# Attention phase: modulation column sums moved to PSUM bank 7, and the retention decay work rescheduled in the first layer

A Trainium2 kernel in raw Bass, reviewed for correctness before it was run.

## The reference

~~~python
import jax, jax.numpy as jnp
from jax import lax
import numpy as np
D_MODEL = 1024
BATCH = 1
SEQ = 512
DEPTH = 2
GRID_W = 64
CTX_LEN = 256
HEAD_DIM = 64
GROUP_W = D_MODEL // 4
A_HEADS = GROUP_W // HEAD_DIM
A_KV = A_HEADS // 2
B_HEADS = GROUP_W // HEAD_DIM
B_KV = B_HEADS // 2
F_CH = 64
F_GROUPS = GROUP_W // F_CH
R_HEADS = GROUP_W // HEAD_DIM
MIX_W = 4 * GROUP_W
Q_BLOCK = 128
WINDOW = 128
RET_CHUNK = 128
ROPE_THETA = 10000.0
FF_DIM = -(-8 * D_MODEL // (3 * 256)) * 256
ALPHA = (2.0 * DEPTH) ** 0.25
BETA = (8.0 * DEPTH) ** -0.25
NORM_EPS = 1e-6
NEG_INF = -1e30
F32 = jnp.float32
SPLITS = (A_HEADS * HEAD_DIM, A_KV * HEAD_DIM, A_KV * HEAD_DIM,
          B_HEADS * HEAD_DIM, B_KV * HEAD_DIM, B_KV * HEAD_DIM,
          F_GROUPS * F_CH,
          GROUP_W, GROUP_W, GROUP_W, GROUP_W)
SPLIT_IDX = tuple(int(i) for i in np.cumsum(SPLITS)[:-1])
IN_W = sum(SPLITS)
kernel_name = 'hybrid_parallel_group_dit_block'
def layer_norm(x, w=None, b=None):
    xf = x.astype(F32)
    mu = jnp.mean(xf, -1, keepdims=True)
    var = jnp.mean(jnp.square(xf - mu), -1, keepdims=True)
    y = (xf - mu) * lax.rsqrt(var + NORM_EPS)
    if w is not None:
        y = y * w.astype(F32) + b.astype(F32)
    return y.astype(x.dtype)
def rms_norm(x, w):
    xf = x.astype(F32)
    y = xf * lax.rsqrt(jnp.mean(jnp.square(xf), -1, keepdims=True) + NORM_EPS) * w.astype(F32)
    return y.astype(x.dtype)
def modulate(x, shift, scale):
    return layer_norm(x) * (1.0 + scale) + shift
def post_norm(x, y, w, b):
    return layer_norm(ALPHA * x + y, w, b)
def heads(t):
    return t.reshape(t.shape[:-1] + (t.shape[-1] // HEAD_DIM, HEAD_DIM))
def group_q(q, n_kv):
    return q.reshape(q.shape[:2] + (n_kv, q.shape[2] // n_kv, q.shape[3]))
def rope_tables(pos, n_freq):
    inv = ROPE_THETA ** (-jnp.arange(n_freq, dtype=F32) / n_freq)
    ang = pos[:, None] * inv[None, :]
    return jnp.cos(ang), jnp.sin(ang)
def rotate(x, cos, sin):
    f = cos.shape[-1]
    c = cos[None, :, None, :].astype(x.dtype)
    s = sin[None, :, None, :].astype(x.dtype)
    x1, x2 = x[..., :f], x[..., f:]
    return jnp.concatenate([x1 * c - x2 * s, x2 * c + x1 * s], -1)
def rope_2d(x, tab):
    cos_r, sin_r, cos_c, sin_c = tab
    h = x.shape[-1] // 2
    return jnp.concatenate([rotate(x[..., :h], cos_r, sin_r), rotate(x[..., h:], cos_c, sin_c)], -1)
def gqa_attend(q, k, v, sink):
    s = jnp.einsum('bqkgd,bskd->bkgqs', q, k).astype(F32) * (q.shape[-1] ** -0.5)
    if sink is not None:
        snk = jnp.broadcast_to(sink.astype(F32)[None, :, :, None, None], s.shape[:-1] + (1,))
        p = jax.nn.softmax(jnp.concatenate([s, snk], -1), axis=-1)[..., :-1]
    else:
        p = jax.nn.softmax(s, axis=-1)
    o = jnp.einsum('bkgqs,bskd->bqkgd', p.astype(v.dtype), v)
    return o.reshape(o.shape[:2] + (-1,))
def global_attention(q, k, v):
    B, S, KV, G, d = q.shape
    nb = S // Q_BLOCK
    qb = jnp.moveaxis(q.reshape(B, nb, Q_BLOCK, KV, G, d), 1, 0)
    o = lax.map(lambda blk: gqa_attend(blk, k, v, None), qb)
    return jnp.moveaxis(o, 0, 1).reshape(B, S, -1)
def window_attention(q, k, v, k_c, v_c, sink):
    B, S, KV, G, d = q.shape
    nb = S // Q_BLOCK
    w3 = 3 * Q_BLOCK
    lc = k_c.shape[1]
    qb = q.reshape(B, nb, Q_BLOCK, KV, G, d)
    def band(t):
        tp = jnp.pad(t, ((0, 0), (Q_BLOCK, Q_BLOCK), (0, 0), (0, 0))).reshape(B, nb + 2, Q_BLOCK, KV, d)
        return jnp.concatenate([tp[:, :-2], tp[:, 1:-1], tp[:, 2:]], axis=2)
    kw, vw = band(k), band(v)
    scale = d ** -0.5
    s_loc = jnp.einsum('bnqkgd,bnskd->bnkgqs', qb, kw).astype(F32) * scale
    blk = jnp.arange(nb, dtype=jnp.int32)[:, None]
    qpos = blk * Q_BLOCK + jnp.arange(Q_BLOCK, dtype=jnp.int32)[None, :]
    kpos = (blk - 1) * Q_BLOCK + jnp.arange(w3, dtype=jnp.int32)[None, :]
    kp = kpos[:, None, :]
    valid = (jnp.abs(kp - qpos[:, :, None]) <= WINDOW) & (kp >= 0) & (kp < S)
    s_loc = jnp.where(valid[None, :, None, None], s_loc, NEG_INF)
    s_ctx = jnp.einsum('bnqkgd,bskd->bnkgqs', qb, k_c).astype(F32) * scale
    s_snk = jnp.broadcast_to(sink.astype(F32)[None, None, :, :, None, None], s_loc.shape[:-1] + (1,))
    p = jax.nn.softmax(jnp.concatenate([s_loc, s_ctx, s_snk], -1), axis=-1)
    p_loc = p[..., :w3].astype(v.dtype)
    p_ctx = p[..., w3:w3 + lc].astype(v.dtype)
    o = (jnp.einsum('bnkgqs,bnskd->bnqkgd', p_loc, vw)
         + jnp.einsum('bnkgqs,bskd->bnqkgd', p_ctx, v_c))
    return o.reshape(B, S, -1)
def fourier_mix(u, f_mix):
    B, L, _ = u.shape
    ug = u.astype(F32).reshape(B, L, F_GROUPS, F_CH)
    z = jnp.fft.fft2(ug, axes=(1, 3), norm='ortho').real.astype(u.dtype)
    return jnp.einsum('blgc,gce->blge', z, f_mix).reshape(B, L, -1)
def retention_scan(q, k, v, log_g, state0):
    Bn, L, H, _ = q.shape
    n = L // RET_CHUNK
    def chunks(t):
        return t.reshape(Bn, n, RET_CHUNK, H, t.shape[-1]).transpose(1, 0, 3, 2, 4)
    idx = jnp.arange(RET_CHUNK, dtype=F32)
    diff = idx[:, None] - idx[None, :]
    decay_in = jnp.where(diff >= 0, jnp.exp(log_g[:, None, None] * jnp.maximum(diff, 0.0)), 0.0)
    xi = jnp.exp(log_g[:, None] * (idx + 1.0))[None, :, :, None]
    zeta = jnp.exp(log_g[:, None] * (RET_CHUNK - 1.0 - idx))[None, :, :, None]
    g_chunk = jnp.exp(log_g * RET_CHUNK)[None, :, None, None]
    def step(state, blk):
        qi, ki, vi = blk
        inner = jnp.einsum('bhqd,bhsd->bhqs', qi, ki) * decay_in
        o = jnp.einsum('bhqs,bhsv->bhqv', inner, vi) + jnp.einsum('bhqd,bhdv->bhqv', qi, state) * xi
        state = state * g_chunk + jnp.einsum('bhsd,bhsv->bhdv', ki * zeta, vi)
        return state, o
    state, o = lax.scan(step, state0, (chunks(q), chunks(k), chunks(v)))
    return o.transpose(1, 0, 3, 2, 4).reshape(Bn, L, H, v.shape[-1]), state
def retention_state(k, v, log_g):
    L = k.shape[1]
    w = jnp.exp(log_g[:, None] * (L - 1.0 - jnp.arange(L, dtype=F32))[None, :])
    return jnp.einsum('blhd,blhv,hl->bhdv', k, v, w)
def bidir_retention(ql, kl, vl, qc, kc, vc, log_g, need_ctx):
    Bn, _, H, dk = ql.shape
    zeros = jnp.zeros((Bn, H, dk, vl.shape[-1]), F32)
    o_l = 0.0
    o_c = 0.0
    for direction in range(2):
        f = (lambda t: t[:, ::-1]) if direction == 1 else (lambda t: t)
        lg = log_g[direction]
        if need_ctx:
            oc, s_ctx = retention_scan(f(qc), f(kc), f(vc), lg, zeros)
            o_c = o_c + f(oc)
        else:
            s_ctx = retention_state(f(kc), f(vc), lg)
        ol, _ = retention_scan(f(ql), f(kl), f(vl), lg, s_ctx)
        o_l = o_l + f(ol)
    return o_l, (o_c if need_ctx else None)
def retention_out(o, g, gn_w):
    mu = jnp.mean(o, -1, keepdims=True)
    var = jnp.mean(jnp.square(o - mu), -1, keepdims=True)
    on = ((o - mu) * lax.rsqrt(var + NORM_EPS)).reshape(o.shape[:2] + (-1,)) * gn_w.astype(F32)
    return (jax.nn.silu(g.astype(F32)) * on).astype(g.dtype)
def swiglu(h, w_gu, w_dn):
    g, u = jnp.split(h @ w_gu, 2, axis=-1)
    return (jax.nn.silu(g) * u) @ w_dn
def mixer(hl, hc, w_in, a_qn, a_kn, b_sink, f_mix, r_decay, r_gn, w_out, grid_tab, seq_tab, need_ctx):
    pl = jnp.split(hl @ w_in, SPLIT_IDX, axis=-1)
    pc = jnp.split(hc @ w_in, SPLIT_IDX, axis=-1)
    qa = rope_2d(rms_norm(heads(pl[0]), a_qn), grid_tab)
    ka = rope_2d(rms_norm(heads(pl[1]), a_kn), grid_tab)
    ka_c = rms_norm(heads(pc[1]), a_kn)
    va, va_c = heads(pl[2]), heads(pc[2])
    a_l = global_attention(group_q(qa, A_KV), jnp.concatenate([ka, ka_c], 1), jnp.concatenate([va, va_c], 1))
    sink = b_sink.reshape(B_KV, B_HEADS // B_KV)
    qb = rope_2d(heads(pl[3]), grid_tab)
    kb = rope_2d(heads(pl[4]), grid_tab)
    kb_c, vb, vb_c = heads(pc[4]), heads(pl[5]), heads(pc[5])
    b_l = window_attention(group_q(qb, B_KV), kb, vb, kb_c, vb_c, sink)
    f_l = fourier_mix(pl[6], f_mix)
    log_g = jax.nn.log_sigmoid(r_decay.astype(F32))
    cos_t, sin_t = seq_tab
    kscale = HEAD_DIM ** -0.5
    qr = rotate(heads(pl[7]), cos_t, sin_t).astype(F32)
    kr = rotate(heads(pl[8]), cos_t, sin_t).astype(F32) * kscale
    o_l, o_c = bidir_retention(qr, kr, heads(pl[9]).astype(F32),
                               heads(pc[7]).astype(F32), heads(pc[8]).astype(F32) * kscale,
                               heads(pc[9]).astype(F32), log_g, need_ctx)
    r_l = retention_out(o_l, pl[10], r_gn)
    y_l = jnp.concatenate([a_l, b_l, f_l, r_l], -1) @ w_out
    if not need_ctx:
        return y_l, None
    a_c = gqa_attend(group_q(rms_norm(heads(pc[0]), a_qn), A_KV), ka_c, va_c, None)
    b_c = gqa_attend(group_q(heads(pc[3]), B_KV), kb_c, vb_c, sink)
    f_c = fourier_mix(pc[6], f_mix)
    r_c = retention_out(o_c, pc[10], r_gn)
    y_c = jnp.concatenate([a_c, b_c, f_c, r_c], -1) @ w_out
    return y_l, y_c
def setup_inputs(seed: int = 0) -> dict:
    key = jax.random.key(seed)
    ks = jax.random.split(key, 20)
    D = D_MODEL
    def nrm(k, shape, s):
        return jax.random.normal(k, shape, F32) * s
    gamma0 = 1.0 - 2.0 ** (-5.0 - jnp.arange(R_HEADS, dtype=F32))
    decay_logit = jnp.log(gamma0 / (1.0 - gamma0))
    return {
        'x': nrm(ks[0], (BATCH, SEQ, D), 1.0),
        'c': nrm(ks[1], (BATCH, D), 1.0),
        'ctx': nrm(ks[2], (BATCH, CTX_LEN, D), 1.0),
        'c_ctx': nrm(ks[3], (D,), 1.0),
        'w_mod': nrm(ks[4], (DEPTH, D, 6 * D), 0.5 * D ** -0.5),
        'b_mod': nrm(ks[5], (DEPTH, 6 * D), 0.02),
        'w_in': nrm(ks[6], (DEPTH, D, IN_W), D ** -0.5),
        'a_q_norm': 1.0 + nrm(ks[7], (DEPTH, HEAD_DIM), 0.02),
        'a_k_norm': 1.0 + nrm(ks[8], (DEPTH, HEAD_DIM), 0.02),
        'b_sink': nrm(ks[9], (DEPTH, B_HEADS), 0.5),
        'f_mix': nrm(ks[10], (DEPTH, F_GROUPS, F_CH, F_CH), F_CH ** -0.5),
        'r_decay': decay_logit[None, None, :] + nrm(ks[11], (DEPTH, 2, R_HEADS), 0.05),
        'r_gn_w': 1.0 + nrm(ks[12], (DEPTH, GROUP_W), 0.02),
        'w_out': nrm(ks[13], (DEPTH, MIX_W, D), BETA * MIX_W ** -0.5),
        'ln1_w': 1.0 + nrm(ks[14], (DEPTH, D), 0.02),
        'ln1_b': nrm(ks[15], (DEPTH, D), 0.02),
        'w_gate_up': nrm(ks[16], (DEPTH, D, 2 * FF_DIM), D ** -0.5),
        'w_down': nrm(ks[17], (DEPTH, FF_DIM, D), BETA * FF_DIM ** -0.5),
        'ln2_w': 1.0 + nrm(ks[18], (DEPTH, D), 0.02),
        'ln2_b': nrm(ks[19], (DEPTH, D), 0.02),
    }
def reference(x, c, ctx, c_ctx, w_mod, b_mod, w_in, a_q_norm, a_k_norm, b_sink, f_mix, r_decay,
              r_gn_w, w_out, ln1_w, ln1_b, w_gate_up, w_down, ln2_w, ln2_b):
    S = x.shape[1]
    rows = S // GRID_W
    t = jnp.arange(rows * GRID_W, dtype=jnp.int32)
    row = (t // GRID_W).astype(F32)
    col = (t % GRID_W).astype(F32)
    axis_freq = HEAD_DIM // 4
    grid_tab = rope_tables(row, axis_freq) + rope_tables(col, axis_freq)
    seq_tab = rope_tables(t.astype(F32), HEAD_DIM // 2)
    for layer in range(DEPTH):
        need_ctx = layer < DEPTH - 1
        mod_l = jax.nn.silu(c) @ w_mod[layer] + b_mod[layer]
        sh1, sc1, g1, sh2, sc2, g2 = [m[:, None, :] for m in jnp.split(mod_l, 6, axis=-1)]
        mod_c = jax.nn.silu(c_ctx) @ w_mod[layer] + b_mod[layer]
        csh1, csc1, cg1, csh2, csc2, cg2 = jnp.split(mod_c, 6, axis=-1)
        y_l, y_c = mixer(modulate(x, sh1, sc1), modulate(ctx, csh1, csc1), w_in[layer],
                         a_q_norm[layer], a_k_norm[layer], b_sink[layer], f_mix[layer], r_decay[layer],
                         r_gn_w[layer], w_out[layer], grid_tab, seq_tab, need_ctx)
        x = post_norm(x, g1 * y_l, ln1_w[layer], ln1_b[layer])
        x = post_norm(x, g2 * swiglu(modulate(x, sh2, sc2), w_gate_up[layer], w_down[layer]),
                      ln2_w[layer], ln2_b[layer])
        if need_ctx:
            ctx = post_norm(ctx, cg1 * y_c, ln1_w[layer], ln1_b[layer])
            ctx = post_norm(ctx, cg2 * swiglu(modulate(ctx, csh2, csc2), w_gate_up[layer], w_down[layer]),
                            ln2_w[layer], ln2_b[layer])
    return x
_drawn_inputs = setup_inputs
def setup_inputs(seed=0):
    import zlib
    import numpy as np
    out = dict(_drawn_inputs(seed))
    spreads = {}
    factors = {'ctx': 3.921,
     'c_ctx': 2.954,
     'b_mod': 5.306,
     'a_q_norm': 33.922,
     'a_k_norm': 29.09,
     'b_sink': 25.64,
     'r_gn_w': 51.831}
    for name, (base, spread) in spreads.items():
        noise = np.random.default_rng([zlib.crc32(name.encode()), seed]).standard_normal(out[name].shape)
        drawn = base * np.exp(spread * noise) if base else spread * noise
        out[name] = __import__('jax').numpy.asarray(drawn.astype(out[name].dtype))
    for name, factor in factors.items():
        out[name] = (out[name] * factor).astype(out[name].dtype)
    return out
~~~

## The kernel before

This version passed the check below.

Parts that the change does not touch are left out, as marked.

~~~python
from contextlib import ExitStack
import numpy as np
import concourse.bass as bass
from concourse import mybir
ALU = mybir.AluOpType
ACT = mybir.ActivationFunctionType
F32 = mybir.dt.float32
R32 = mybir.dt.float32r
AX = mybir.AxisListType.X
P = 128
D = 1024
DEPTH = 2
CTX, SEQ = 256, 512
TOK = CTX + SEQ
NT = TOK // P
CT = CTX // P
HD = 64
FF = 2816
FC = FF // P
HALF = FC // 2
KC = D // P
GRID_W = 64
ALPHA = (2.0 * DEPTH) ** 0.25
EPS = 1e-6
NEG = -1e30
RING = 8
LAT = list(range(CT, NT))
ALL = list(range(NT))
LATENT_FIRST = LAT + ALL[0:CT]
SEGMENTS = {"win": [4] * 9, "modB": [0] * 8, "modG": [0] * 4, "wout": [4] * 4,
            "gu0": [4] * HALF, "dn0": [4, 4, 3, 3, 4, 4], "gu1": [4] * HALF, "dn1": [4, 4, 3, 4, 4, 3]}
KEPT = (3, 8)
NORM_SPOT = {(0, 1): (4, 5, 7), (0, 2): (3, 5, 6), (1, 1): (1,)}
MOD_BLOCKS = {"modA": [0, 1, 2, 3], "modB": [6, 7, 8, 9], "modG": [4, 5], "modC": [10, 11]}
START_TILES = [2, 3, 0, 4, 1, 5]
# ... lines 36 to 57 left out
FFN_MODS = {(0, 0): [(1, "modA", 0), (0, "modC", 0), (1, "modA", 1), (0, "modC", 1)],
# ... lines 59 to 63 left out
def ffn_plan():
    when, unit = {}, 0
    for half, items in FFN_MODS.items():
        total = sum(4 * 2 * streams_of(item) for item in items)
        spent, when[half] = 0, [[] for _ in range(HALF)]
        for n, item in enumerate(items):
            for part in range(4):
                when[half][spent * (HALF - 2) // total].append((unit, n, item, part))
                spent += 2 * streams_of(item)
                unit += 1
    return when
FFN_WHEN = ffn_plan()
# ... lines 76 to 107 left out
def build(nc, x, c, ctx_in, c_ctx, w_mod, b_mod, w_in, a_q_norm, a_k_norm, b_sink, f_mix, r_decay,
# ... lines 109 to 111 left out
    with stack:
# ... lines 113 to 120 left out
        X = place("resid", [P, NT, D])
        act_hi = place("act_hi", [P, KC, TOK], R32)
        HI_END = at[0]
        act_lo = place("act_lo", [P, KC, TOK], R32)
        LO_END = at[0]
        fill_acc = place("fill_acc", [P, 2, 512], offset=LO_END - 12288)
        g_mat = place("g_mat", [P, 2, 256], offset=LO_END - 4096)
        stage = place("stage", [P, 2, 2048])
        RING_AT = at[0]
        ring_hi = place("ring_hi", [P, RING, 512], R32)
        ring_lo = place("ring_lo", [P, RING, 512], R32)
        PR = at[0]
        at[0] += 62720
        BR = at[0]
# ... lines 135 to 202 left out
        c_pairs = place("c_pairs", [P, 2 * KC + 32])
        pick_row = place("pick_row", [P, 2])
        mod_col = place("mod_col", [P, 4, KC, 2])
        ssq = place("ssq", [P, NT, 6])
# ... lines 207 to 225 left out
        ps = stack.enter_context(nc.psum_tensor("ps", [P, 8, 512], F32))
        sems = {}
        def sem(*name):
            key = "_".join(str(n) for n in name)
            if key not in sems:
                sems[key] = stack.enter_context(nc.semaphore(key))
# ... lines 232 to 245 left out
        N_CONST = 3
# ... lines 247 to 270 left out
        COL_NO = {item: n for n, item in enumerate([(0, "modA", i) for i in range(4)] + [(0, "modB", i) for i in range(4)]
# ... lines 272 to 280 left out
        GATE_NO = {(l, seg, i): 4 * l + 2 * s + i for l in range(DEPTH) for s, seg in enumerate(("modG", "modC")) for i in range(2)}
        GATE_OUT = {}
# ... lines 283 to 297 left out
        TAIL = LAT[-1]
# ... lines 299 to 350 left out
            return pairs
        def score_banks(l, i, a):
            if i:
                return ps[:, 2 * a:2 * a + 2, :].rearrange("p b n -> p (b n)")
            if l < DEPTH - 1:
                return ps[:, 6 + a, :]
            return ps[:, 6:8, :].rearrange("p b n -> p (b n)")
        def probs_slot(m):
            return probs[:, m % 5, :] if m % 5 < 3 else probs_more[:, m % 5 - 3, :]
        def chunks(pair):
            return (2 * len(pair[3]) + 3) // 4
        def chunks_to(l, i, which=(0, 1, 2)):
            return sum(c in which for pair in attn_pairs(l)[:i] for c in range(chunks(pair)))
        def attn_plan(l):
            total = len(attn_pairs(l))
            first = {0: [], 1: [0], 2: [1], 3: [], 4: [2]}
            turn = {s: first[s] if s < 5 else [s - 2] if s < total + 2 else [] for s in range(total + 3)}
            sums = {0: [], 1: [None] if l == 0 else [], 2: [0], 3: [1], 4: [None] if l == 0 else []}
            read = {s: sums[s] if s < 5 else [s - 3] for s in range(total + 3)}
            beside = {1: 0, 2: 1, 3: 2, 4: 3} if l == 0 else {}
            if l == 0:
                beside.update({7 + 2 * h: 4 + h for h in range(8)})
            keys_at = dict(zip((8, 10, 12, 14, 16, 20) if l == 0 else (6, 7, 11, 12, 13, 15), ALL))
            return turn, read, beside, keys_at
        def attn_keys(l):
            return dict(zip((6, 9, 13, 16) if l == 0 else (9, 10, 11, 13), LAT))
        def attn_columns(l):
            return {4 * n + 6: item for n, item in enumerate(FILL[:4])} if l == 0 else {}
        def ret_items(l):
            return [(c, lat) for c in range(2) for lat in ((True, False) if l < DEPTH - 1 else (True,))]
        def ret_tiles(lat):
            return LAT if lat else ALL[:CT]
        def ret_score_bank(l, c, lat, a):
            return (0 if lat else 2) + a if l < DEPTH - 1 else 2 + 2 * c + a
        def ret_out_bank(l, c, lat):
            return 4 + 2 * c + (not lat) if l < DEPTH - 1 else 6 * c
        def ret_out(l, c):
            return [(slice(CTX, TOK), ret_out_bank(l, c, True))] + ([(slice(0, CTX), ret_out_bank(l, c, False))] if l < DEPTH - 1 else [])
        def ab_banks(l, n):
            return ((0, 6), (4, 5), (0, 6))[n // 2] if l < DEPTH - 1 else ((0, 4), (5, 6))[n // 2]
        SCANS = ((0, 1, 2, 3, 4), (1, 0, 5, 4, 3))
        def state_sums(t):
            return ps[:, 1 + t // 2, (t % 2) * 256:(t % 2) * 256 + 256].rearrange("p (c d e) -> p c d e", c=2, d=2)
        IDLE = ({}, {1: 8, 3: 10, 4: 10})
        FILL = [(0, "modB", i) for i in range(4)] + [(0, "modG", i) for i in range(2)]
        def ffn_acc(half, n):
            return sum(item in COL_NO for item in FFN_MODS[half][:n]) % 3
        def ffn_acc_tile(half, n):
            l, seg, i = FFN_MODS[half][n]
            if seg == "modC":
                return bc[:, :, i * 512:(i + 1) * 512]
            if seg == "modG":
                return gate_keep[:, i:i + 1, :]
            return mod_acc_ffn[:, ffn_acc(half, n), :, :]
        BIAS_ROWS = [(0, "modC"), (1, "modG"), (1, "modC")]
        def ffn_sum_chunk(half, n):
            last = max(f for f in range(HALF) for _, m, _, part in FFN_WHEN[half][f] if m == n and part == 3)
# ... lines 408 to 416 left out
        MID = (DEPTH - 1, 1)
# ... lines 418 to 423 left out
        NORMS = [(l, w) for l in range(DEPTH) for w in (1, 2)]
        def signals(name, l):
# ... lines 426 to 437 left out
            return {
                "win_acc": sum(blocks) - 4, "gate_silu": 2 * len(token_parts(l)), "wout_acc": 2 * (nt - 1), "dn_acc": 4 * (nt - 1),
                "pre_ready": sum(blocks), "post_ready": sum(blocks) - CT, "qk_T": sum(blocks),
                "qk_read": sum(blocks), "ssq_ready": NT, "squares": NT, "rms_sd": NT, "qkw_in": 32 if l == 0 else 48, "qkw_set": 1, "sink_set": 1,
                "scores_a_ready": n_attn, "scores_b_ready": n_attn, "neg_ready": 2 * n_attn, "probs_ready": 2 * n_attn,
                "probs_T_done": chunks_to(l, n_attn), "probs_T_act": chunks_to(l, n_attn, (0, 2)),
                "probs_T_dve": chunks_to(l, n_attn, (1,)), "den_ready": n_attn, "values_done": n_attn, "scaled": 2 * n_attn,
# ... lines 445 to 453 left out
        def need(e, name, l, n):
            before = NORMS[:NORMS.index(l)] if isinstance(l, tuple) else range(l)
            e.wait_ge(sem(name), n + sum(signals(name, k) for k in before))
        block = stack.enter_context(nc.Block())
# ... lines 458 to 643 left out
        def _(pe):
# ... lines 645 to 661 left out
            def start_columns(n, bank):
                pe.wait_ge(sem("start_rows_ready"), n + 1)
                for q in range(4):
                    mm = nc.tensor.matmul(ps[:, bank, 2 * q:2 * q + 2], mod_rows[:, n % 2, q * P:(q + 1) * P], pick_row[:, :],
                                          start=True, stop=True, skip_group_check=True)
                mm.then_inc(col_out, 1)
            def start_transposes(n):
                pe.wait_ge(sem("start_xn"), n + 1)
                if n >= 2:
                    pe.wait_ge(sem("start_raw"), n - 1)
                for k in range(KC):
                    mm = nc.tensor.transpose(ps[:, 4 + 2 * (n % 2) + k // 4, (k % 4) * P:(k % 4 + 1) * P],
                                             xn[:, n % 2, k * P:(k + 1) * P], ident[:, :])
                mm.then_inc(sem("start_T"), 1)
            def column_sums(item, acc, bank, col):
                n = streams_of(item)
                for q in range(4):
                    for o in range(n):
                        mm = nc.tensor.matmul(ps[:, bank, col + n * q + o:col + n * q + o + 1], acc[:, o, q * P:(q + 1) * P],
                                              ones[:, :], start=(q + o == 0), stop=True, skip_group_check=True)
                mm.then_inc(col_out, 1)
            def fill_rows(half):
                l, seg, i = FILL[half // 2]
                u = UNIT0[(l, seg)] + 2 * i + half % 2
                unit_wait(pe, u)
                for k in range(KC):
                    j = k % 4
                    mm = nc.tensor.matmul(ps[32 * j:32 * j + 32, 7, 256:512], c_pairs[:, 2 * k:2 * k + 32],
                                          stage[:, u % 2, k * 256:(k + 1) * 256], start=(k < 4), stop=(k >= 4),
                                          skip_group_check=True)
                mm.then_inc(mod_used, 1)
            def fill_columns(n):
                pe.wait_ge(fill_read, 2 * n + 2)
                for q in range(4):
                    mm = nc.tensor.matmul(ps[:, 1, 488 + 2 * q:490 + 2 * q], fill_acc[:, n % 2, q * P:(q + 1) * P], pick_row[:, :],
                                          start=True, stop=True, skip_group_check=True)
                mm.then_inc(col_out, 1)
            def mod_gates(l, seg, bank):
                if (l, seg) == (0, "modG"):
                    pe.wait_ge(fill_read, 2 * len(FILL))
                    pe.wait_ge(gate_keep_in, 32)
                elif seg == "modG":
                    pe.wait_ge(ffn_mod_used, ffn_units((l - 1, 1)))
                else:
                    pe.wait_ge(ffn_mod_used, ffn_units_to((l, 0), FFN_MODS[(l, 0)].index((l, seg, 1))))
                for i in range(2):
                    n = GATE_OUT[(l, seg, i)]
                    for o in range(streams_of((l, seg, i))):
                        if n + o >= 2:
                            pe.wait_ge(gate_read, n + o - 1)
                        add_up = pick_gate[:, o:o + 1] if (l, seg) == (0, "modG") else ones[:, :]
                        part = gate_keep[:, i, :] if seg == "modG" else bc[:, o, i * 512:(i + 1) * 512]
                        nc.tensor.matmul(ps[:, bank + (n + o) % 2, :], add_up.to_broadcast([P, P]), part,
                                         start=True, stop=True).then_inc(gate_out, 1)
            def transposes(key, n):
                need(pe, "xn_ready", key, n + 1)
                if n > 0:
                    need(pe, "h_ready", key, n)
                    if shared_modulation(key, n - 1):
                        nt = len(tiles_of(key[0]))
                        need(pe, "h_half", key, signals("h_half", key) - (nt - n))
                for k in range(KC):
                    mm = nc.tensor.transpose(ps[:, 6 + k // 4, (k % 4) * P:(k % 4 + 1) * P], xn[:, n % 2, k * P:(k + 1) * P],
# ... lines 725 to 735 left out
            def project(l):
# ... lines 737 to 763 left out
                def bank_free(b, t):
# ... lines 765 to 768 left out
                    else:
                        pb = min(b, 3) - 1 if t in block_tiles(l, min(b, 3) - 1) else min(b, 3) - 2
                        need(pe, "pre_ready", l, pre_count(l, pb, block_tiles(l, pb).index(t)))
                def slices(b, js, some):
                    tiles = block_tiles(l, b)
# ... lines 774 to 841 left out
            def first_scores(l, heads):
                g, t, b, keys = attn_pairs(l)[0]
                n = len(keys) * P
                for c0 in range(0, n, 512):
                    c1 = min(c0 + 512, n)
                    for a in heads:
# ... lines 848 to 851 left out
                        if c1 == n:
                            mm.then_inc(sem("scores_b_ready" if a else "scores_a_ready"), 1)
            def attention(l):
                pairs = attn_pairs(l)
                total = len(pairs)
                rows = [slice(0, HD), slice(HD, P)]
                turn, read, beside, keys_at = attn_plan(l)
                out = {"o": 0, "fill": 0, "key": 0}
                def scores(i):
# ... lines 861 to 879 left out
                    for c0, k0, m in runs:
# ... lines 881 to 886 left out
                        for a in range(2):
                            for j, (kk, which) in enumerate(masks):
                                o = c0 + (kk - k0) * P
                                last[a] = nc.tensor.matmul(flat[a][:, o:o + P], ident_r[:, :], mask_r[:, which, :],
                                                           start=False, stop=(j == len(masks) - 1), skip_group_check=True)
                    last[0].then_inc(sem("scores_a_ready"), 1)
                    last[1].then_inc(sem("scores_b_ready"), 1)
                def transpose_probs(i):
# ... lines 895 to 907 left out
                                                     probs_slot(2 * i + a)[:, k * P:(k + 1) * P], ident[:, :])
                        mm.then_inc(sem("probs_T_done"), 1)
                def bank_read():
                    if out["o"]:
                        need(pe, "o_lo", l, out["o"])
                    if out["fill"]:
                        pe.wait_ge(fill_read, out["fill"])
                    if out["key"]:
                        need(pe, "qk_read", l, sum(len(block_tiles(l, b)) for b in range(3)) + out["key"])
                def values(i):
                    g, t, b, keys = pairs[i]
                    n = len(keys)
                    out["o"] += 1
                    need(pe, "probs_T_act", l, chunks_to(l, i + 1, (0, 2)))
                    if chunks_to(l, i + 1, (1,)):
                        need(pe, "probs_T_dve", l, chunks_to(l, i + 1, (1,)))
                    for j, k in enumerate(keys):
                        for a in range(2):
                            mm = nc.tensor.matmul(ps[rows[a], 7, 0:P], v_attn[g][:, k, rows[a]],
                                                  probs_T[i % 2][:, (a * n + j) * P:(a * n + j + 1) * P],
                                                  start=(j == 0), stop=(j == n - 1), skip_group_check=True)
                    mm.then_inc(sem("values_done"), 1)
                columns = attn_columns(l)
                for s in range(1, total + 3):
                    if s == 1:
                        need(pe, "pre_ready", l, pre_count(l, 3, 3))
                    elif s <= total:
                        need(pe, "probs_ready", l, 2 * s)
                    if s in columns:
                        fill_columns(FILL.index(columns[s]))
                    if s < total:
                        scores(s)
                    for i in turn[s]:
                        transpose_probs(i)
                    if s in IDLE[l]:
                        bank_read()
                        keep_clock(7, IDLE[l][s])
                    if s == total:
                        channel_mix(l)
                        key_values(l)
                    for i in read[s]:
                        bank_read()
                        if s in beside:
                            fill_rows(beside[s])
                            out["fill"] += 1
                        if s in keys_at:
                            key_transpose(l, keys_at[s])
                            out["key"] += 1
                        if i is not None:
                            values(i)
            def key_values(l):
                need(pe, "v_decayed", l, NT)
                for t in ALL:
                    d0, d1 = 1 if t == SCANS[1][2] else 0, 1 if t == LAT[0] else 2
                    for c in range(2):
                        for a in range(2):
                            h, half = 2 * c + a, slice(a * HD, (a + 1) * HD)
                            mm = nc.tensor.matmul(state_sums(t)[half, c, d0:d1, :], k_tok[:, NT - 1 - t, h * HD:(h + 1) * HD],
                                                  v_decay[:, t, h, d0:d1, :], start=True, stop=True, skip_group_check=True)
                mm.then_inc(sem("state_sums"), 1)
            def channel_mix(l):
                need(pe, "mix_in", l, 80)
                for ch in range(2):
                    for w in range(2):
                        mm = nc.tensor.matmul(ps[:, 0, ch * 256 + w * P:ch * 256 + (w + 1) * P], chan[:, w, :], mix_bd[:, ch, :],
                                              start=True, stop=True, skip_group_check=True)
                mm.then_inc(sem("g_done"), 1)
            def fourier(l):
                need_ctx = l < DEPTH - 1
                tiles = tiles_of(l)
                need(pe, "g_ready", l, 1)
                if attn_columns(l):
                    pe.wait_ge(col_read, COL_NO[FILL[3]] + 1)
                for n, t in enumerate(tiles):
                    if n == 4:
                        need(pe, "ab_ready", l, 2)
                    if t == CT:
# ... lines 985 to 1047 left out
            def retention(l):
                half = [slice(0, HD), slice(HD, P)]
                def outputs(i):
# ... lines 1051 to 1058 left out
                    for n, t in enumerate(ret_tiles(lat)):
                        cols = slice(n * P, (n + 1) * P)
                        steps = [SCANS[d].index(t) if t in SCANS[d] else 5 for d in range(2)]
                        for d in range(2):
                            for a in range(2):
# ... lines 1064 to 1306 left out
        def _(act):
# ... lines 1308 to 1315 left out
            def norm_steps(key, tiles):
# ... lines 1317 to 1363 left out
                if key == MID:
# ... lines 1365 to 1395 left out
                    return
                for step in range(nt + 2):
                    for s, n in ((3, step - 2), (2, step - 1), (4, step - 2), (1, step), (5, step - 2)):
                        if not 0 <= n < nt:
                            continue
# ... lines 1401 to 1413 left out
            def project(l):
# ... lines 1415 to 1439 left out
                for b in range(3):
# ... lines 1441 to 1452 left out
                    for n, t in enumerate(tiles):
# ... lines 1454 to 1457 left out
                        if b > 0:
                            need(act, "post_ready", l, pre_count(l, b - 1, block_tiles(l, b - 1).index(t)))
                        if b < 2:
                            w = slice(256 if kv_only(l, b, t) else 0, 384)
# ... lines 1462 to 1510 left out
            def attention(l):
                pairs = attn_pairs(l)
                total = len(pairs)
                turn, read, beside, keys_at = attn_plan(l)
                base = sum(len(block_tiles(l, b)) for b in range(3))
# ... lines 1516 to 1522 left out
                def fill_hi(half):
                    act.wait_ge(mod_used, half + 1)
                    n, h = divmod(half, 2)
                    if 2 <= n < 4:
                        act.wait_ge(col_out, COL_NO[FILL[n - 2]] + 1)
                    to = fill_acc[:, n % 2, :] if n < 4 else gate_keep[:, n - 4, :]
                    a.activation(to[:, h * 256:(h + 1) * 256], ps[:, 7, 256:512], ACT.Copy).then_inc(fill_read, 1)
                def read_keys(t):
# ... lines 1531 to 1533 left out
                def out_hi(i):
                    g, t, b, _ = pairs[i]
                    a.activation(act_hi[:, 2 * "AB".index(g) + b, t * P:(t + 1) * P], ps[:, 7, 0:P], ACT.Copy).then_inc(sem("o_hi"), 1)
                def loads(s):
                    if s == 4:
# ... lines 1539 to 1549 left out
                        need(act, "pos_in", l, 16)
                        act.wait_ge(sem("lg_set"), 1)
                        for d in range(2):
                            a.activation(zeta[:, :, d], lg[:, l, d, :], ACT.Exp, scale=pos[:, 256 + d:257 + d])
                        a.activation(chunk_decay[:, :], lg_half[:, l, :, :].rearrange("p d c -> p (d c)"), ACT.Exp,
                                     scale=float(P)).then_inc(sem("zeta_ready"), 1)
                for s in range(1, total + 3):
                    loads(s)
                    if s == total // 2 + 4:
                        need(act, "values_done", l, total // 2)
                        act.dma_start(dft[:, :, :], tab["dft"]).then_inc(sem("dft_in"), 16)
                    for i in turn[s]:
                        read_T(i, 0)
                    if s < total:
                        probabilities(l, s, 0)
                        probabilities(l, s, 1)
                    for i in turn[s]:
                        if chunks(pairs[i]) > 2:
                            read_T(i, 2)
                    for i in read[s]:
                        if i is not None:
                            need(act, "values_done", l, i + 1)
                        if s in beside:
                            fill_hi(beside[s])
                        if s in keys_at:
                            read_keys(keys_at[s])
                        if i is not None:
                            out_hi(i)
                    if s == 10:
                        need(act, "inner_arg", l, 1)
                        a.activation(inner[:, :, :], inner[:, :, :], ACT.Exp).then_inc(sem("inner_exp"), 1)
                    if s == total + 1:
                        need(act, "g_done", l, 1)
                        a.activation(g_mat[:, :, :], ps[:, 0, :].rearrange("p (c n) -> p c n", c=2), ACT.Copy).then_inc(sem("g_ready"), 1)
                        for d in range(2):
                            for c in range(2):
                                ins = a.activation(xi[:, d, c, :], pos[:, d * P:(d + 1) * P], ACT.Exp, scale=lg_half[:, l, d, c:c + 1])
                        ins.then_inc(sem("xi_ready"), 1)
            def fourier(l):
                need_ctx = l < DEPTH - 1
                tiles = tiles_of(l)
                need(act, "values_done", l, len(attn_pairs(l)))
                for n, t in enumerate(tiles[::2]):
                    need(act, "ab_done", l, 2 * n + 2)
                    for half, bank in enumerate(ab_banks(l, 2 * n)):
                        a.activation(four_ab[:, t:t + 2, :].rearrange("p t (c a n) -> p a (t c) n", c=4, a=2)[:, half, :, :],
                                     ps[:, bank, :].rearrange("p (c n) -> p c n", c=8), ACT.Copy,
                                     scale=1.0 if t >= CT else (SEQ / CTX) ** 0.5).then_inc(sem("ab_ready"), 1)
                need(act, "o_hi", l, len(attn_pairs(l)))
                need(act, "o_lo", l, len(attn_pairs(l)))
                act.dma_start(centre[:, :, :], tab["centre"]).then_inc(sem("gn_in"), 16)
                if need_ctx:
                    need(act, "four_done", l, 2)
                    a.activation(four_eo[:, :, 0:CTX], ps[:, 5, :].rearrange("p (c n) -> p c n", c=2), ACT.Copy).then_inc(sem("four_copied"), 1)
                for ch in range(2):
                    need(act, "four_done", l, ch + (3 if need_ctx else 1))
                    a.activation(four_eo[:, ch, CTX:TOK], ps[:, 6 + ch, :], ACT.Copy).then_inc(sem("four_copied"), 1)
# ... lines 1607 to 1713 left out
            def modulate(k):
# ... lines 1715 to 1724 left out
                a.activation(act_hi[:, k, rest], xnT[:, k, rest], ACT.Copy).then_inc(sem("start_hi"), 1)
            for step in range(NT + 2):
                if step < NT:
                    t = START_TILES[step]
                    act.wait_ge(sem("start_var"), step + 1)
                    a.activation(st[:, t, 31:32], st[:, t, 30:31], ACT.Sqrt, bias=eps[:, :]).then_inc(sem("start_sd"), 1)
                if step == NT:
                    start_row_read(0, 0)
                n = step - 2
                if n >= 0:
                    t = START_TILES[n]
# ... lines 1736 to 1773 left out
        def _(dve):
# ... lines 1775 to 1812 left out
            def norm_steps(key, tiles, first):
# ... lines 1814 to 1876 left out
                if key == MID:
# ... lines 1878 to 1901 left out
                    return
                for step in range(nt + 3):
                    if 0 < step <= nt:
                        affine(step - 1)
                    low_part(step - 3)
                    modulate_half(step - 2)
                    if last and step == nt - 1:
                        for h in range(2):
                            tail_part(h)
                        done(v.bn_aggr(st[:, TAIL, 18:20], st[:, TAIL, 0:18]), "var1")
                    elif step < nt:
                        first(step, tiles[step])
                        link(half_stats(tiles[step], 0, 1))
                        variance(tiles[step], 0, "var1")
                    if 0 < step <= nt and not last:
                        second_scale(step - 1)
            def prepare(l):
                need(dve, "qkw_in", l, 32 if l == 0 else 48)
# ... lines 1920 to 2014 left out
            def maximum(l, i, a):
                g, t, b, keys = attn_pairs(l)[i]
                n = len(keys) * P + (g == "B")
                need(dve, "scores_b_ready" if a else "scores_a_ready", l, i + 1)
                flat = score_banks(l, i, a)
                m = 2 * (i % 2) + a
                v.tensor_reduce(negmax[:, m:m + 1], flat[:, 0:n], AX, ALU.max, negate=True).then_inc(sem("neg_ready"), 1)
            def denominators(l, i):
# ... lines 2023 to 2026 left out
                v.reciprocal(rden[:, m], expsum[:, m]).then_inc(sem("den_ready"), 1)
            def read_columns(item, bank, col):
                n = streams_of(item)
                dst, bias = col_slots(item)
# ... lines 2031 to 2036 left out
            def ffn_terms(half, f):
                for u, n, item, part in FFN_WHEN[half][f]:
# ... lines 2039 to 2046 left out
                            ins = term(acc[:, o, :], mod_stage[:, u % 2, k, :], c_silu[:, o, 2 * part + k:2 * part + k + 1],
                                       part + k == 0)
                        if k == 0:
                            link(ins)
                    if part == 3 and item in GATE_NO:
                        link(ins)
                        r, n_s = slice(32 * item[2], 32 * item[2] + 1), streams_of(item)
                        dve.wait_ge(bias_row_in[item[2]], 16 * (BIAS_ROWS.index(item[:2]) + 1))
                        ins = v.tensor_tensor(acc[r, 0:n_s, :], acc[r, 0:n_s, :],
                                              bias_row[r, :].unsqueeze(1).to_broadcast([1, n_s, 512]), ALU.add)
                    done(ins, "ffn_mod_used")
            def attention(l):
                pairs = attn_pairs(l)
                total = len(pairs)
                def read_T(i):
                    n = min(8, 2 * len(pairs[i][3])) - 4
                    need(dve, "probs_T_done", l, chunks_to(l, i) + 2)
                    if i >= 2:
                        need(dve, "values_done", l, i - 1)
                    v.tensor_copy(probs_T[i % 2][:, 4 * P:(4 + n) * P], ps[:, 5, 0:n * P]).then_inc(sem("probs_T_dve"), 1)
                def out_low(i):
                    g, t, b, _ = pairs[i]
                    ch, c = 2 * "AB".index(g) + b, slice(t * P, (t + 1) * P)
                    need(dve, "o_hi", l, i + 1)
                    low(act_lo[:, ch, c], ps[:, 7, 0:P], act_hi[:, ch, c]).then_inc(sem("o_lo"), 1)
                columns, late_keys = attn_columns(l), attn_keys(l)
                turn, read, beside, keys_at = attn_plan(l)
                for s in range(1, total + 3):
                    if s in columns:
                        if s < total:
                            need(dve, "scores_a_ready", l, s + 1)
                        read_columns(columns[s], 1, 488)
                    if 2 <= s < total + 1:
                        denominators(l, s - 1)
                    if s < total:
                        maximum(l, s, 0)
                        maximum(l, s, 1)
                    if s == 2:
                        dve.wait_ge(ring_used, win_last_slot(l, 3) + 1)
                        done(v.memset(mix_bd[:, :, :], 0.0), "mix_zero")
                    for i in turn[s]:
                        if chunks(pairs[i]) > 1:
                            read_T(i)
                    for i in read[s]:
                        if i is not None:
                            out_low(i)
                    if s in late_keys:
                        arrange_keys(l, late_keys[s])
                    if s in (7, 8, 12):
                        inner_decay(l, s)
                    if s == total + 1:
                        scan(l)
            def scan(l):
                need(dve, "zeta_ready", l, 1)
                need(dve, "state_sums", l, 1)
                for d in range(2):
                    ins = v.tensor_copy(state[:, d, :, 0, :], state_sums(SCANS[d][0])[:, :, d, :])
                for i in range(1, 5):
                    link(ins)
                    for d in range(2):
                        for c in range(2):
                            ins = v.scalar_tensor_tensor(state[:, d, c, i, :], state[:, d, c, i - 1, :], chunk_decay[:, 2 * d + c:2 * d + c + 1],
                                                         state_sums(SCANS[d][i])[:, c, d, :], ALU.mult, ALU.add)
                done(ins, "state_set")
            def inner_decay(l, step):
                if step == 7:
                    need(dve, "pos_in", l, 16)
                    link(v.tensor_scalar(gap[:, :], pos[:, 0:P], pos[:, 259:260], pos[:, 258:259], ALU.mult, ALU.add))
                    for h in range(4):
                        ins = v.tensor_scalar_mul(inner[:, h, :], gap[:, :], lg[:, l, 0, h:h + 1])
                    link(ins)
                elif step == 8:
                    for h in range(4):
                        ins = v.scalar_tensor_tensor(inner[:, h, :], gap[:, :], lg[:, l, 1, h:h + 1], inner[:, h, :], ALU.mult, ALU.min)
                    done(ins, "inner_arg")
                else:
                    need(dve, "inner_exp", l, 1)
                    done(v.tensor_tensor(inner[:, :, :], inner[:, :, :], ident[:, :].unsqueeze(1).to_broadcast([P, 4, P]), ALU.add), "inner_set")
            def fourier_unfold(l):
                need(dve, "four_copied", l, 3 if l < DEPTH - 1 else 2)
                for c0, n in ([(0, CTX)] if l < DEPTH - 1 else []) + [(CTX, SEQ)]:
                    h = n // 2
                    even, odd = four_eo[:, :, c0 + 1:c0 + h], four_eo[:, :, c0 + h + 1:c0 + n]
                    v.tensor_copy(four_y[:, :, c0:c0 + n:h], four_eo[:, :, c0:c0 + h + 1:h])
                    v.tensor_tensor(four_y[:, :, c0 + 1:c0 + h], even, odd, ALU.add)
                    ins = v.tensor_tensor(four_y[:, :, c0 + h + 1:c0 + n][:, :, ::-1], even, odd, ALU.subtract)
                done(ins, "four_ready")
            def fourier_low(l, ch):
                need(dve, "four_hi", l, ch + 1)
                c = slice(0 if l < DEPTH - 1 else CTX, TOK)
                done(low(act_lo[:, 4 + ch, c], four_y[:, ch, c], act_hi[:, 4 + ch, c]), "four_lo")
            def retention(l):
                items = ret_items(l)
                per = len(items) // 2
                live = slice(0 if l < DEPTH - 1 else CTX, TOK)
                def decays(i):
                    c, lat = items[i]
                    nt = len(ret_tiles(lat))
                    if c and not lat:
                        need(dve, "ret_values", l, 2)
# ... lines 2147 to 2184 left out
            def up_half(l, fh):
# ... lines 2186 to 2192 left out
                for f in range(HALF):
# ... lines 2194 to 2199 left out
                    for n, item in enumerate(FFN_MODS[(l, fh)]):
                        if item in COL_NO and ffn_sum_chunk((l, fh), n) == f:
                            read_columns(item, sum_bank(l, fh, f), 384 + 16 * (COL_NO[item] % 2))
                    chunk(f)
                    ffn_terms((l, fh), f)
# ... lines 2205 to 2221 left out
            def start_constants():
# ... lines 2223 to 2225 left out
                v.reduce_sum(row_pick, ident[:, :].rearrange("p (a r) -> p r a", a=2)[:, 0:2, :], AX)
                link(v.reduce_sum(pick_row[:, :], ident[:, :].rearrange("p (j o) -> p o j", j=4)[:, 0:2, :], AX))
                done(v.tensor_tensor(pick_gate[:, :], pick_row[:, :], ident[:, 2:3].to_broadcast([P, 2]), ALU.add), "start_set")
            def start_bias():
                dve.wait_ge(sem("b_T"), 1)
# ... lines 2231 to 2241 left out
            done(v.memset(eps[:, :], EPS), "eps_set")
            for step in range(NT + 1):
                if step < NT:
                    t = START_TILES[step]
                    dve.wait_ge(x_in[t], 16)
                    half_stats(t, 17, 0)
                    link(half_stats(t, 17, 1))
                    variance(t, 17, "start_var")
                if step == 0:
                    start_constants()
                if step == 3:
                    start_bias()
                n = step - 1
                if n >= 0:
                    t = START_TILES[n]
# ... lines 2257 to 2302 left out
_INS = ["x", "c", "ctx", "c_ctx", "w_mod", "b_mod", "w_in", "a_q_norm", "a_k_norm", "b_sink", "f_mix", "r_decay",
        "r_gn_w", "w_out", "ln1_w", "ln1_b", "w_gate_up", "w_down", "ln2_w", "ln2_b"]
_OUTS = [((1, SEQ, D), "float32")]
def kernel(**inputs):
# ... lines 2307 to 2312 left out
    for name in _INS:
        a = _np.ascontiguousarray(inputs[name])
        arrays[f"in_{name}_dram"] = a
        args.append(nc.dram_tensor(f"in_{name}_dram", a.shape, _mybir.dt.from_np(a.dtype), kind="ExternalInput").ap())
    for i, (shape, dtype) in enumerate(_OUTS):
        dt = _mybir.dt.from_np(_np.dtype(dtype))
        args.append(nc.dram_tensor(f"out_{i}_dram", shape, dt, kind="ExternalOutput").ap())
# ... lines 2320 to 2324 left out
~~~

## The change

The four modulation column sums of the first layer leave score bank 1 and go to spare columns of bank 7. The PE then issues them in the slot where bank 7 is already reserved for fill rows, key transposes and attention outputs. This takes the column matmuls out of the path ahead of `scores(s)`, and the Vector engine no longer waits for a full score before it reads them. The decay-matrix steps of retention move to later attention steps in layer 0 through `inner_steps`, away from the busy early steps. Layer 1 keeps its schedule.

~~~diff
--- before.py
+++ after.py
@@ -375,8 +375,10 @@
         def attn_keys(l):
             return dict(zip((6, 9, 13, 16) if l == 0 else (9, 10, 11, 13), LAT))
         def attn_columns(l):
             return {4 * n + 6: item for n, item in enumerate(FILL[:4])} if l == 0 else {}
+        def inner_steps(l):
+            return (17, 18, 22) if l == 0 else (7, 8, 12)
         def ret_items(l):
             return [(c, lat) for c in range(2) for lat in ((True, False) if l < DEPTH - 1 else (True,))]
         def ret_tiles(lat):
             return LAT if lat else ALL[:CT]
@@ -692,9 +694,9 @@
                 mm.then_inc(mod_used, 1)
             def fill_columns(n):
                 pe.wait_ge(fill_read, 2 * n + 2)
                 for q in range(4):
-                    mm = nc.tensor.matmul(ps[:, 1, 488 + 2 * q:490 + 2 * q], fill_acc[:, n % 2, q * P:(q + 1) * P], pick_row[:, :],
+                    mm = nc.tensor.matmul(ps[:, 7, P + 2 * q:P + 2 + 2 * q], fill_acc[:, n % 2, q * P:(q + 1) * P], pick_row[:, :],
                                           start=True, stop=True, skip_group_check=True)
                 mm.then_inc(col_out, 1)
             def mod_gates(l, seg, bank):
                 if (l, seg) == (0, "modG"):
@@ -932,10 +934,8 @@
                     if s == 1:
                         need(pe, "pre_ready", l, pre_count(l, 3, 3))
                     elif s <= total:
                         need(pe, "probs_ready", l, 2 * s)
-                    if s in columns:
-                        fill_columns(FILL.index(columns[s]))
                     if s < total:
                         scores(s)
                     for i in turn[s]:
                         transpose_probs(i)
@@ -952,8 +952,10 @@
                             out["fill"] += 1
                         if s in keys_at:
                             key_transpose(l, keys_at[s])
                             out["key"] += 1
+                        if s + 1 in columns:
+                            fill_columns(FILL.index(columns[s + 1]))
                         if i is not None:
                             values(i)
             def key_values(l):
                 need(pe, "v_decayed", l, NT)
@@ -1574,9 +1576,9 @@
                         if s in keys_at:
                             read_keys(keys_at[s])
                         if i is not None:
                             out_hi(i)
-                    if s == 10:
+                    if s == inner_steps(l)[1] + 2:
                         need(act, "inner_arg", l, 1)
                         a.activation(inner[:, :, :], inner[:, :, :], ACT.Exp).then_inc(sem("inner_exp"), 1)
                     if s == total + 1:
                         need(act, "g_done", l, 1)
@@ -2071,12 +2073,8 @@
                     low(act_lo[:, ch, c], ps[:, 7, 0:P], act_hi[:, ch, c]).then_inc(sem("o_lo"), 1)
                 columns, late_keys = attn_columns(l), attn_keys(l)
                 turn, read, beside, keys_at = attn_plan(l)
                 for s in range(1, total + 3):
-                    if s in columns:
-                        if s < total:
-                            need(dve, "scores_a_ready", l, s + 1)
-                        read_columns(columns[s], 1, 488)
                     if 2 <= s < total + 1:
                         denominators(l, s - 1)
                     if s < total:
                         maximum(l, s, 0)
@@ -2087,14 +2085,16 @@
                     for i in turn[s]:
                         if chunks(pairs[i]) > 1:
                             read_T(i)
                     for i in read[s]:
+                        if s + 1 in columns:
+                            read_columns(columns[s + 1], 7, P)
                         if i is not None:
                             out_low(i)
                     if s in late_keys:
                         arrange_keys(l, late_keys[s])
-                    if s in (7, 8, 12):
-                        inner_decay(l, s)
+                    if s in inner_steps(l):
+                        inner_decay(l, inner_steps(l).index(s))
                     if s == total + 1:
                         scan(l)
             def scan(l):
                 need(dve, "zeta_ready", l, 1)
@@ -2108,15 +2108,15 @@
                             ins = v.scalar_tensor_tensor(state[:, d, c, i, :], state[:, d, c, i - 1, :], chunk_decay[:, 2 * d + c:2 * d + c + 1],
                                                          state_sums(SCANS[d][i])[:, c, d, :], ALU.mult, ALU.add)
                 done(ins, "state_set")
             def inner_decay(l, step):
-                if step == 7:
+                if step == 0:
                     need(dve, "pos_in", l, 16)
                     link(v.tensor_scalar(gap[:, :], pos[:, 0:P], pos[:, 259:260], pos[:, 258:259], ALU.mult, ALU.add))
                     for h in range(4):
                         ins = v.tensor_scalar_mul(inner[:, h, :], gap[:, :], lg[:, l, 0, h:h + 1])
                     link(ins)
-                elif step == 8:
+                elif step == 1:
                     for h in range(4):
                         ins = v.scalar_tensor_tensor(inner[:, h, :], gap[:, :], lg[:, l, 1, h:h + 1], inner[:, h, :], ALU.mult, ALU.min)
                     done(ins, "inner_arg")
                 else:
~~~

## The check

The check is the build for the chip, then a run in the instruction-level simulator with its race detector on. The run must end, and the outputs must be finite and agree with the reference within bounds. The ways it can end:

A. it passes
B. a data race: two accesses to the same memory (SBUF, PSUM or DRAM) that nothing orders, a PSUM bank conflict among them
C. a semaphore race: a wait that different increments can meet, or an increment or clear that is not ordered with a wait and can change what the wait sees
D. deadlock or hang: instructions wait on each other for ever, whether the build finds the cycle, the simulator stops, or the run times out
E. NaN or inf turns up in an output or on the way
F. wrong values: finite, but they differ from the reference by more than the check allows
G. a read of memory that was never written or still holds another tile's data, or an access out of bounds
H. the build refuses the kernel: no space, an operand or instruction that the hardware rules do not allow, or a check of the builder such as low-precision accumulation
I. the chip stops the program with an error

## The review, before the run

**Trips.** For layer 0, `columns` has keys 6, 10, 14, 18, so the new code fires at s = 5, 9, 13, 17. There `read[s] = [s - 3]` has one entry, which is not None. Each column sum is therefore issued once, and `values(i)` follows at once on the PE.

**Layout of bank 7.** `values` writes columns 0:128, the new sums take 128:136, and `fill_rows` takes 256:512. The key transposes fall in steps 8, 10, 12, 14, 16, 20, never in a column step. No bytes overlap within a step.

**PE writes against earlier readers.** `bank_read()` runs first and waits on `o_lo`, `fill_read` and `qk_read`. On the DVE, `read_columns` precedes `out_low(i)`, so the next step's `o_lo` wait also covers the column read. For example, step 10 waits for `o_lo` 7, which `out_low(6)` of step 9 raises. Safe.

**Fill counts.** `fill_columns(n)` waits for `fill_read` 2n+2 = 2, 4, 6, 8. The halves concerned are filled by steps 2, 4, 9 and 13. At step 13, half 7 is issued beside n = 2, which needs only 6. No cycle.

**`fill_acc` reuse.** `fill_hi` for n = 2 (steps 7, 9) waits for the column sum of step 5. For n = 3 (steps 11, 13) it waits for that of step 9. Safe.

**Accumulation bits.** `fill_rows` has finished its group before `fill_columns` uses `start=True`, and `values` opens its own groups afterwards. No group is open across another's clear.

**ACT reads of bank 7.** Where `i` is not None, `fill_hi`, `read_keys` and `out_hi` all come after `need(act, "values_done", l, i + 1)`. The PE has then finished its bank 7 work for the step. Safe.

**DVE read of the columns (least trusted).** The sequence on the PE is:

- `fill_columns(FILL.index(columns[s + 1]))`, whose last matmul raises `col_out`;
- `values(i)`, which writes `ps[rows[a], 7, 0:P]` over all 128 partitions.

On the DVE, `read_columns(columns[s + 1], 7, P)` comes before `out_low(i)`. The `o_hi` wait, which follows `values_done`, is inside `out_low`, too late for the column read. `read_columns` is partly hidden, but its callers imply only the `col_out` wait.

At s = 5 the PE passes the column matmuls and enters `values(2)`. Its waits on `probs_T_act` and `probs_T_dve` concern pair 2, whose transposes were read in step 4. Nothing there waits for the column read. So the DVE read of bank 7 and the PE writes of bank 7 are unordered, on the same quadrants. The same holds at steps 9, 13 and 17.

Disjoint columns do not help. The Trainium skill's PSUM page says two engines on one bank and quadrant at once collide whatever the address, and asks for guarding by bank.

The previous code respected this. It waited for `scores_a_ready` s+1 before reading `ps[:, 1, 488:496]`. Scores use at most 768 columns, so they reach only column 256 of bank 1. That wait protected the bank, not bytes. The change deletes it and adds no `values_done` wait in its place.

**Retention decay.** Steps 17 and 18, the ACT exponential at 20 and the DVE add at 22 keep their order through `inner_arg` and `inner_exp`. With 24 pairs all precede the end, and layer 1 keeps 7, 8, 10, 12. One doubt remains: the `dft` load at s = 16 now precedes the first use of `gap`, and the placements are hidden.

**Numerics and shapes.** Same operands, an eight-column output and the same `col_out` order. Unchanged.

A 15%, B 76%, C 1%, D 2%, E 1%, F 3%, G 1%, H 0.5%, I 0.5%.

Forecast: B.

## The result

The version failed with a data race.

~~~text
PsumBankConflict: PSUM bank conflict (core 0): DVE READ(ps) and the earlier PE WRITE(ps) both use PSUM bank 7, partitions 0-31, and nothing orders them: the earlier instruction is PE instruction #969 and engine DVE is only synchronized with PE instructions through #960. Two engines may not access one 2048-byte PSUM bank within the same 32-partition quadrant at the same time, reads included and whether or not their bytes overlap (here partitions 0-63 on PE and 0-127 on DVE): the bank is one single-ported RAM per partition and the hardware does not arbitrate. On trn2 the NEFF runs to completion and NRT reports TRAINIUM_NC_ERROR_TYPE_PSUM_COLLISION (NRT_EXEC_COMPLETED_WITH_ERR, code 1004), a colliding read can return corrupted data and a colliding Activation or DVE write is mostly dropped; measured for every pairing of a PE write, an Activation read or write and a DVE read or write in one block, clean across quadrants and across banks. Order the two with a semaphore wait, or put them on different banks. (neuron-cc's scheduler fences such pairs, in a pass concourse does not run; Tile serializes the accesses to each PSUM bank.)
Prior Instruction I-3405 :  PE Matmult out=[dt.float32@ps_set+3584:[[4096, 64], [1, 128]]] in=[dt.float32@probs_T0_73_set+512:[[1536, 128], [1, 128]], dt.float32@v_A_59_set+512:[[768, 128], [1, 64]]] start_tensor_calc=False stop_tensor_calc=False tile_size=(128, 64) tile_position=(0, 0) 
Current Instruction I-14270 : DVE TensorTensor wait:S[col_out]>=5 out=[dt.float32@mod_col_147_set+32:[[64, 128], [1, 8]]] in=[dt.float32@ps_set+3712:[[4096, 128], [1, 8]], dt.float32@b_col_142_set+24:[[96, 128], [1, 4], [0, 2]]] op=AluOpType.add  update:S[col_read]++1
~~~

## The repair

A later version passed the same check. Against the failing version:

~~~diff
--- before.py
+++ after.py
@@ -2081,18 +2081,19 @@
                         maximum(l, s, 1)
                     if s == 2:
                         dve.wait_ge(ring_used, win_last_slot(l, 3) + 1)
                         done(v.memset(mix_bd[:, :, :], 0.0), "mix_zero")
                     for i in turn[s]:
                         if chunks(pairs[i]) > 1:
                             read_T(i)
                     for i in read[s]:
                         if s + 1 in columns:
+                            need(dve, "o_hi", l, i + 1)
                             read_columns(columns[s + 1], 7, P)
                         if i is not None:
                             out_low(i)
                     if s in late_keys:
                         arrange_keys(l, late_keys[s])
                     if s in inner_steps(l):
                         inner_decay(l, inner_steps(l).index(s))
                     if s == total + 1:
                         scan(l)
~~~

## Why

**The lines.** The change moves the column sums into bank 7 and puts them just before the attention output on the PE:

- `fill_columns(FILL.index(columns[s + 1]))` writes `ps[:, 7, P + 2 * q:P + 2 + 2 * q]`, and its last matmul raises `col_out`.
- `values(i)` follows and writes `ps[rows[a], 7, 0:P]` in the same bank.

On the DVE, `read_columns(columns[s + 1], 7, P)` stands before `out_low(i)`. The wait `need(dve, "o_hi", l, i + 1)` is inside `out_low`, after the column read. The message shows the column read waiting for `S[col_out]>=5` only. That count is reached when the column matmuls end, before `values(i)` has finished.

**The arithmetic.** The DVE operand starts at `ps_set+3712` = 7 × 512 + 128, which is column 128 of bank 7. `COL_NO` gives the four `modA` items 0 to 3, so `FILL[0]` is 4 and its wait is 5. `columns` has `FILL[0]` at key 6, so this read belongs to s = 5.

There `read[5]` is `[2]`, so the PE runs `values(2)`, which reads `probs_T[0]`. The PE instruction has `probs_T0` at offset 512 and `v_A` at offset 512, and writes partitions 0-63 at `ps_set+3584`. That is a = 0, j = 4, the ninth matmul of `values(2)`.

If #960 is the last column matmul and waits are not numbered, the ninth matmul after it is #969, as the message says. The bytes are disjoint, but the bank and the quadrant are the same.

**The same pattern elsewhere.** It recurs at s = 9, 13 and 17. The read is also unordered against ACT. `out_hi(i)` reads `ps[:, 7, 0:P]` after `values_done`, and at s = 9, 13 and 17 `fill_hi` reads bank 7 as well. The message covers reads against reads, but the run reported only the first pair.

**The old code.** It read bank 1 after `need(dve, "scores_a_ready", l, s + 1)`. For i > 0 in layer 0, `score_banks` gives the scores of a = 0 banks 0 and 1. At s = 10, 14 and 18 that wait therefore held the read until the PE had finished the next score writes in bank 1. The change removed it with nothing equivalent for bank 7.

**The repair.** The one added line is `need(dve, "o_hi", l, i + 1)` before `read_columns`. `o_hi` is raised by `out_hi(i)` on ACT. That comes after ACT's own wait for `values_done` i + 1, and after any `fill_hi` of the step. The column read is thus behind the last PE write of `values(i)` and behind ACT's reads of bank 7.

It is a real ordering, so it cures the fault and does not merely silence the checker. It adds no cycle: `values(i)` and `out_hi(i)` do not wait for the column read, and the repaired version ran to the end.

The other side was already closed. `out_low(i)` follows the column read on the DVE, and the next step's `bank_read()` waits for `o_lo`.

A wait on `values_done` in that place would order the PE pair but leave DVE against ACT open (not run). Reading the columns after `out_low(i)` would let `o_lo` rise before the column read, so the next PE write could meet it (not run).

The rescheduling through `inner_steps` and the move of the ACT exponential stay as they are in the passing version, so they have no part in the failure.

**Not settled.** The evidence does not show whether the checker would also have reported the later steps or the ACT pair. The body of `read_columns` is only partly known, from its first two lines and its instruction in the message.

## On a chip

Yes, whenever the two accesses overlap in time: the Trainium skill's PSUM page says the hardware does not arbitrate, the run ends with status 1004, and colliding readers mostly get wrong data, even at disjoint columns. Here that could corrupt modulation values in `mod_col`; the page reports less damage for smaller reads, and this one is eight columns. No chip run of this kernel is shown, so how often the overlap occurs is open.

## The review in hindsight

The review was right in letter, place and trip. The deciding step was to set the PE order `fill_columns`, then `values(i)`, beside the DVE order and to see that the `o_hi` wait is "inside `out_low`, too late for the column read". It also read the deleted `scores_a_ready` wait as a guard of a bank, not of bytes.

There is one real flaw. Under "ACT reads of bank 7" it closed with "Safe" after checking only that the PE had finished. It did not set those ACT reads against the new DVE column read, which was unordered with `out_hi(i)` in the same step. For that reason the missing wait it named, `values_done`, would have been too weak. The visible line `a.activation(act_hi[:, 2 * "AB".index(g) + b, t * P:(t + 1) * P], ps[:, 7, 0:P], ACT.Copy)` shows a third party on the bank, and the repair waits for `o_hi`, which covers it.

## What to carry to other kernels

When a small result moves into spare columns of a PSUM bank, list every engine that touches that bank × quadrant in that step or in any step that may overlap it, reads included, because disjoint bytes give no protection. A semaphore raised by the producing matmul says nothing about later matmuls that the same PE stream puts into that bank. Before deleting a wait that looks unrelated to the data, find which bank traffic it was holding back. Check that its replacement lies behind every earlier use of the new bank by another engine, and check separately that each later user is ordered behind the moved access.
